# A change to a kernel

A Trainium2 kernel in Tile. Each change is traced through the code before it is run; then its result is given, and at the end why.

## The inputs

From the reference program:

~~~python
D_MODEL = 1024
BATCH = 1
SEQ = 512
DEPTH = 2
GRID_W = 64
CTX_LEN = 256
EPS = 1e-6
D_LRU = D_MODEL // 4
LRU_HEADS = 4
LRU_HEAD_DIM = D_LRU // LRU_HEADS
CONV_W = 4
LRU_C = 8.0
MLA_V = 64
MLA_NOPE = 64
MLA_ROPE = 32
MLA_QK = MLA_NOPE + MLA_ROPE
D_MLA = D_MODEL // 2
MLA_HEADS = D_MLA // MLA_V
Q_RANK = 3 * D_MODEL // 8
KV_RANK = D_MODEL // 4
ROPE_FREQS = MLA_ROPE // 4
ROPE_BASE = 10000.0
D_POOL = D_MODEL // 4
POOL_WINDOWS = (2, 4, 8, 16)
POOL_GROUPS = len(POOL_WINDOWS)
POOL_GROUP_DIM = D_POOL // POOL_GROUPS
D_MIX = D_LRU + D_MLA + D_POOL
IN_SPLITS = (D_LRU, 2 * D_LRU, 2 * D_LRU + Q_RANK, 2 * D_LRU + Q_RANK + KV_RANK,
             2 * D_LRU + Q_RANK + KV_RANK + MLA_ROPE)
D_IN = IN_SPLITS[-1] + D_POOL
D_FF = 4 * D_MODEL
Q_BLOCK = 128
kernel_name = "hybrid_rglru_mla_pool_diffusion_block"
F32 = jnp.float32
~~~

The reference program's inputs, by name, type and shape:

~~~text
x: float32 [1, 512, 1024]
c: float32 [1, 1024]
ctx: float32 [1, 256, 1024]
c_ctx: float32 [1024]
w_mod: float32 [2, 1024, 6144]
b_mod: float32 [2, 6144]
g_norm1: float32 [2, 1024]
g_norm2: float32 [2, 1024]
w_in: float32 [2, 1024, 1440]
conv_w: float32 [2, 4, 256]
conv_b: float32 [2, 256]
lru_w_a: float32 [2, 2, 4, 64, 64]
lru_b_a: float32 [2, 2, 256]
lru_w_x: float32 [2, 2, 4, 64, 64]
lru_b_x: float32 [2, 2, 256]
lru_lambda: float32 [2, 2, 256]
g_q_lat: float32 [2, 384]
w_uq: float32 [2, 384, 768]
g_kv_lat: float32 [2, 256]
w_ukv: float32 [2, 256, 1024]
g_qn: float32 [2, 96]
g_kn: float32 [2, 96]
w_pool: float32 [2, 4, 64, 64]
pool_scale: float32 [2, 256]
w_out: float32 [2, 1024, 1024]
w_ff1: float32 [2, 1024, 4096]
w_ff2: float32 [2, 4096, 1024]
~~~

## The kernel

This version passes the check below. Parts that the changes do not touch are left out, as marked.

~~~python
from contextlib import ExitStack
import numpy as np
import concourse.bass as bass
import concourse.tile as tile
from concourse import mybir
from concourse._compat import with_exitstack
F32 = mybir.dt.float32
F32R = mybir.dt.float32r
I32 = mybir.dt.int32
BF16 = mybir.dt.bfloat16
AF = mybir.ActivationFunctionType
ALU = mybir.AluOpType
AX = mybir.AxisListType
D = 1024
L = 512
C = 256
T = L + C
GAP = 2
TG = T + GAP
CTX = L + GAP
DEPTH = 2
# ... lines 22 to 27 left out
HEADS = 8
# ... lines 29 to 31 left out
D_FF = 4096
KD = D // 128
W = 776
NSK = 5
FLOW = (
# ... lines 37 to 43 stand in the diff
NGROUP = NCH // GF
# ... lines 45 to 50 stand in the diff
    "tb0 zkr f1 q0 de1 ka0 de0 q1 qz0 ro0 KP0 f1 qz1 q2 sc0 KS0 sc1 KB0 lg0 qz2 QP0 VA0 QP1 lg1 gz0 qe0 lo0 gz1 "
    "QS0 KD0 lo1 VA1 S0 KP1 QS1 S1 S2 KS1 S3 S4 X0 KB1 X1 F0 S5 S6 f1 S7 QP3 QP2 S8 KD1 QS3 X2 S9 QS2 KP2 S10 F1 "
    "S11 f1 F2 S12 X3 KS2 S13 X4 F3 S14 X5 S15 X6 F4 S16 F5 X7 QP5 S17 f1 KB2 F6 S18 S19 S20 QP4 S21 F7 X8 S22 "
    "QS4 VA2 F8 KD2 S23 KP3 VA3 S24 QS5 X9 f1 KS3 S25 X10 S26 S27 F9 X11 F10 F11 S28 E0 X12 S29 S30 QP7 S31 X13 "
    "E1 KB3 F12 f1 S32 S33 QP6 E2 S34 S35 X14 F13 QS6 X15 KD3 S36 E3 S37 E4 F14 f1 F15 S38 QS7 f1 X16 S39 E5 X17 "
# ... lines 56 to 71 left out
EARLY, LATE = (0, 1, 6, 7), (2, 3, 4, 5)
# ... lines 73 to 77 left out
def block_names():
    names = []
    for l in range(DEPTH):
# ... lines 81 to 86 left out
        names += [(l, "out", h, j) for h in range(2) for j in range(KD // 2)]
        names += [(l, "ff1", c) for c in range(NCH)]
        names += [(l, "ff2", g, m) for g in range(NGROUP) for m in range(KD)]
    return names
BLOCKS = block_names()
BLOCK_AT = {n: i for i, n in enumerate(BLOCKS)}
PRM = {}
_n = 0
for _name, _w in (("g1", 8), ("g2", 8), ("cw", 8), ("cb", 2), ("ba", 4), ("bx", 4), ("lam", 4), ("gq", 3), ("gkv", 2),
# ... lines 96 to 99 left out
CST_IDENT, CST_R, CST_SELK, CST_SELQ, CST_KR = 0, 128, 256, 258, 259
NCST = 260
class Weights:
    def __init__(self, K, order, loads, splits):
        self.K, self.order, self.loads, self.splits = K, order, loads, splits
        self.at = self.loaded = self.split = 0
        self.raw, self.parts = {}, {}
        self.asked = []
    def advance(self, at):
        K, nc = self.K, self.K.nc
        while self.loaded < min(len(self.order), at + 1 + self.loads):
            name = self.order[self.loaded]
            raw = K.rawp.tile([128, 1024], F32, tag="raw", name="raw")
            K.load(raw, K.wb[BLOCK_AT[name]])
            self.raw[name] = raw
            self.loaded += 1
        while self.split < min(self.loaded, at + 1 + self.splits):
            name = self.order[self.split]
            if name[1] == "ff1":
                self.split += 1
                continue
            raw = self.raw.pop(name)
            hi = K.wp.tile([128, 1024], F32R, tag="w", name="whi")
            if name[2:] == ("kr",):
                nc.scalar.copy(hi, raw)
                r3, h3 = (t.rearrange("p (k m) -> p k m", k=KD)[:, :, 0:64] for t in (raw, hi))
                nc.vector.tensor_tensor(h3, r3, h3.bitcast(F32), ALU.subtract)
                self.parts[name] = (hi,)
                self.split += 1
                continue
            lo = K.wp.tile([128, 1024], F32R, tag="w", name="wlo")
            nc.scalar.copy(hi, raw)
            nc.vector.tensor_tensor(lo, raw, hi.bitcast(F32), ALU.subtract)
            self.parts[name] = (hi, lo)
            self.split += 1
    def get(self, name):
        if self.order is None:
            self.asked.append(name)
            return (FAKE,) if name[2:] == ("kr",) else (FAKE, FAKE)
        assert self.order[self.at] == name, (self.order[self.at], name)
        self.advance(self.at)
        self.at += 1
        self.loads = 3
        return self.parts.pop(name)
    def get_raw(self, name):
        if self.order is None:
            self.asked.append(name)
            return FAKE
        assert self.order[self.at] == name, (self.order[self.at], name)
        self.loads = 1 if self.order[min(self.at + 4, len(self.order) - 1)][1] == "ff1" else 3
        self.advance(self.at)
        self.at += 1
        return self.raw.pop(name)
class Fake:
    def __getattr__(self, name):
        return self
    def __call__(self, *a, **k):
        return self
    def __getitem__(self, i):
        return self
    def __enter__(self):
# ... lines 161 to 164 left out
class Kernel:
    def __init__(self, tc, args, pools, order):
        self.tc, self.nc = tc, tc.nc
        (self.x0, self.wb, self.pw, self.prm_d, self.cst_d, self.tbl, self.cvec, self.out, self.xd, self.yd, self.kd, self.xp, self.cd, self.xf, self.hd) = args
        (self.cp, self.sp, self.rawp, self.wp, self.tp, self.rowp, self.pp) = pools
        self.w = Weights(self, order, 3, 2)
        self.fill = []
        self.layer = 0
        self.stage_name, self.before, self.within = None, [], []
    def slot(self, name, dt=F32):
        tag = "f" if name in FLOW[self.layer].split() else "s"
        return self.sp.tile([128, W], dt, tag=tag, name=name, bufs=NFLOW if tag == "f" else NSLOT)
    def tiny(self, n, name="ty", tag="ty"):
        return self.tp.tile([128, n], F32, tag=tag, name=name, bufs=16)
    def psA(self, name="pa"):
        return self.pp.tile([128, 1024], F32, tag="A", name=name, bufs=2)
    def psB(self, name="pb"):
        return self.pp.tile([128, 512], F32, tag="B", name=name, bufs=4)
    def par(self, l, name, i=0):
        at, w = PRM[name]
# ... lines 185 to 191 left out
    def move(self, what, out, in_):
        if PLACE[what][self.layer] == "s":
            return self.nc.scalar.copy(out, in_)
# ... lines 195 to 199 left out
        if e == "g":
            return self.nc.gpsimd.tensor_scalar(out, in_, scale, 0.0, ALU.mult, ALU.add)
        return self.nc.vector.tensor_scalar(out, in_, scale, None, ALU.mult)
    def plus(self, what, out, in_, bias):
# ... lines 204 to 217 stand in the diff
        self.tt(name + ".l", lo[:, 0:n], src[:, 0:n], hi[:, 0:n].bitcast(F32), ALU.subtract)
        return hi, lo
    def rsqrt(self, v, n, r=None, sign=1.0):
        nc = self.nc
        ln, y, a, b = (self.tiny(n, f"rs{i}") for i in range(4))
        r = self.tiny(n, "rs4") if r is None else r
# ... lines 224 to 229 left out
    def rsqrt_dve(self, v, n, r=None, sign=1.0):
        nc = self.nc
        i, g = (self.tp.tile([128, n], I32, tag="ty", name=f"ri{j}", bufs=16) for j in range(2))
# ... lines 233 to 235 left out
        for j in range(3):
            a, b = (self.tiny(n, f"rn{k}") for k in range(2))
            o = self.tiny(n, "rn2") if r is None or j < 2 else r
            f = sign if j == 2 else 1.0
            nc.vector.tensor_tensor(a, y, y, ALU.mult)
            nc.vector.scalar_tensor_tensor(b, a, -0.5 * f, v, ALU.mult, ALU.mult)
# ... lines 242 to 247 stand in the diff
            self.tc.keep_in_program_order(ins)
    def stage(self, name, tables=None):
        if self.w.order is None:
            return
        if name == self.stage_name:
            return
        self.stage_name = name
        self.before, self.within = self.within[-8:], []
        if tables:
            self.queue(self.nc.scalar.preload_act_table_set(tables))
            self.before, self.within = self.within, []
    def queue(self, ins):
        for p in self.before:
            self.tc.add_manual_dep(ins.ins, p.name, mybir.DependencyInfo(
                mybir.DependencyClass.NoSync, mybir.DependencyReason.DATA), reason="table set")
        self.within.append(ins.ins)
    def fn(self, out, in_, func, **kw):
        ins = self.nc.scalar.activation(out, in_, func, **kw)
        if self.w.order is not None:
            self.queue(ins)
    def run_fill(self, n=1):
        for _ in range(n):
            if self.fill:
                self.fill.pop(0)()
    def consts(self):
        nc, cp = self.nc, self.cp
        self.cv = cp.tile([128, 16], F32, name="cv")
        self.load(self.cv, self.cvec)
        self.w.advance(-1) if self.w.order is not None else None
        self.cst = cp.tile([128, NCST], F32, name="cst")
        self.prm = cp.tile([128, DEPTH * NPRM], F32, name="prm")
        nc.gpsimd.dma_start(out=self.cst, in_=self.cst_d)
        nc.gpsimd.dma_start(out=self.prm, in_=self.prm_d)
        self.ident = self.cst[:, 0:128]
        self.ones = cp.tile([128, 1], F32, name="ones")
        nc.vector.memset(self.ones, 1.0)
        cs = cp.tile([128, 16], F32, name="cs")
        self.fn(cs, self.cv, AF.Silu)
        self.stage("start", "natural_log_exp_and_others")
# ... lines 287 to 291 left out
        nc.vector.tensor_tensor(self.ct[:, :, 2:4], c3, self.ct[:, :, 0:2].bitcast(F32), ALU.subtract)
    def decay(self, l):
        nc = self.nc
        at = l * NPRM + PRM["lam"][0]
# ... lines 296 to 314 left out
    def mod_block(self, l, g, n, kk):
        nc = self.nc
        hi, lo = self.w.get((l, "mod", g, n, kk))
        if kk == 0:
            self.modps = self.psB("modps")
        ps = self.modps
        for j in range(2):
            for i, w in enumerate((hi, lo)):
# ... lines 323 to 339 left out
    def mod_rows(self, todo):
        nc = self.nc
        raw, acc = {}, {}
        items = [(l, g, h * 8 + i) for l, g, h in todo for i in range(8)]
        def load(at):
            l, g, i = items[at]
            raw[at] = self.rawp.tile([128, 1024], F32, tag="raw", name="modraw")
            self.load(raw[at], self.wb[BLOCK_AT[l, "modt", g * 16 + i]])
        def item(at):
            if self.cb is None:
                self.cb = [self.wp.tile([128, 1024], F32, tag="w", name=f"cb{v}") for v in range(2)]
                for v, c in enumerate(self.cb):
# ... lines 352 to 359 left out
            r = raw.pop(at)
            junk = self.sp.tile([128, 1024], BF16, tag="f", name="junk", bufs=NFLOW)
            nv = streams(l, g)
            for v, c in enumerate(self.cb[:nv]):
                nc.vector.scalar_tensor_tensor(junk, r, 1.0, c, ALU.mult, ALU.mult,
                                               accum_out=acc[l, g][:, v * 16 + i:v * 16 + i + 1])
            if i % 8 == 7:
                h = slice(i - 7, i + 1)
# ... lines 368 to 379 left out
        at = l * NPRM + PRM[f"g{which}"][0]
# ... lines 381 to 386 left out
    def square(self, k, x, n, pool=False):
        nc = self.nc
        def sq_of(o):
            if pool:
                nc.gpsimd.tensor_tensor(o[:, 0:n], x[:, 0:n], x[:, 0:n], ALU.mult)
            else:
                nc.scalar.activation(o[:, 0:n], x[:, 0:n], AF.Square)
# ... lines 394 to 396 left out
        else:
            sq = self.slot("sq")
            sq_of(sq)
            add = nc.vector if k == KD - 1 else self.at("sq.a")
            add.tensor_tensor(self.acc[:, 0:n], self.acc[:, 0:n], sq[:, 0:n], ALU.add)
    def scaled(self, k, x, s, sh, ctx):
        nc = self.nc
        hi, lo = self.slot("xh", F32R), self.slot("xl", F32R)
        if sh is not None:
            nc.gpsimd.tensor_copy(hi[:, L:CTX], sh[:, :, k])
            nc.gpsimd.tensor_tensor(lo[:, L:CTX], sh[:, :, k], hi[:, L:CTX].bitcast(F32), ALU.subtract)
        for v, a, b, e in ((0, 0, 0, L),) + (((1, L, CTX, C),) if ctx else ()):
            sc = s[:, v, k:k + 1]
            nc.scalar.activation(hi[:, b:b + e], x[:, a:a + e], AF.Copy, scale=sc)
            nc.vector.scalar_tensor_tensor(lo[:, b:b + e], x[:, a:a + e], sc, hi[:, b:b + e].bitcast(F32),
                                           ALU.mult, ALU.subtract)
        return hi, lo
    def token_sums(self, sq, cols, ps, at, step, nt, first, last):
        nc = self.nc
        n = cols.shape[1] if self.w.order is not None else 1
        for tt in range(nt):
            o = at + tt * step
            nc.tensor.matmul(ps[:, o:o + n], lhsT=sq[:, tt * 128:(tt + 1) * 128], rhs=cols, start=first, stop=last)
    def norm_sums(self, ctx):
        nc = self.nc
        nt = 6 if ctx else 4
        ps = self.psB("nsum")
        self.token_sums(self.acc, self.ones, ps, 0, 1, nt, True, True)
        v = self.tiny(nt)
        nc.vector.tensor_scalar(v, ps[:, 0:nt], 1.0 / D, EPS, ALU.mult, ALU.add)
        return self.rsqrt(v, nt)
    def spread(self, r, nt):
        nc = self.nc
        out = []
        for a, b in ((0, 4), (4, nt)):
# ... lines 432 to 437 left out
            out.append(ps)
        return out
    def norm_spread(self, r, ctx):
        nc = self.nc
        ps = self.spread(r, 6 if ctx else 4)
        rb = self.slot("rb")
        nc.gpsimd.memset(rb[:, L:CTX], 1.0)
        nc.scalar.copy(rb[:, 0:L], ps[0])
        if ctx:
            nc.scalar.copy(rb[:, CTX:TG], ps[1][:, 0:C])
        return rb
    def gemm_mod(self, ps, w, xs, ctx, hook=None, ks=KORD, shift=True):
        if ctx and not shift:
            segs = [(ps[:, 0:512], slice(0, 512)), (ps[:, CTX:TG], slice(CTX, TG))]
        elif ctx:
            segs = [(ps[:, 0:512], slice(0, 512)), (ps[:, 512:TG], slice(512, TG))]
        else:
            segs = [(ps[:, 256:512], slice(0, 256)), (ps[:, 512:CTX + 256], slice(256, CTX))]
        for at, k in enumerate(ks):
            if at == 4 and hook:
                hook()
            wk = [t[:, k * 128:(k + 1) * 128] for t in w]
            if len(wk) == 1:
                for i in range(2):
                    for p, c in segs:
                        self.nc.tensor.matmul(p, lhsT=wk[0], rhs=xs[k][i][:, c], start=k == 0 and i == 0,
                                         stop=k == KD - 1 and i == 1)
                continue
            self.mm3(wk, xs[k], [(p, slice(0, 128), c) for p, c in segs], k == 0, k == KD - 1)
    def scaled_out(self, ps, ctx, name="t"):
# ... lines 468 to 471 left out
        nc.vector.tensor_tensor(t[:, 0:n], ps[:, o:o + n], self.rb[:, 0:n], ALU.mult)
        return t
    def biased(self, t, dst, ctx, func=AF.Identity):
        nc = self.nc
        nc.scalar.activation(dst[0], t[:, 0:L], func, bias=t[:, L:L + 1])
        if ctx:
            nc.scalar.activation(dst[1], t[:, CTX:TG], func, bias=t[:, L + 1:L + 2])
    def in_tile(self, l, m, ctx, hook=None):
        w = self.w.get((l, "in", m))
        ps = self.psA("inps")
# ... lines 482 to 490 left out
    def lru_conv(self, l, i, t):
# ... lines 492 to 497 left out
        for a, b, e in ((0, 0, L), (CTX, L, C)):
            o = xc[:, b:b + e]
            if PLACE["conv"][l] == "s":
                nc.scalar.activation(o, xp[:, a:a + e], AF.Identity, scale=self.par(l, "cw", i), bias=self.par(l, "cb", i))
            else:
                nc.vector.tensor_scalar(o, xp[:, a:a + e], self.par(l, "cw", i), self.par(l, "cb", i), ALU.mult, ALU.add)
# ... lines 504 to 507 left out
    def lru_gates(self, l, i, xc, xcs, w):
        nc = self.nc
        st = []
        for d in range(2):
            gates = []
            for gate, bias in enumerate(("ba", "bx")):
                ps = self.psA("gps")
                at = ((d * 2 + gate) * 2 + i) * 128
                self.mm3([t[:, at:at + 128] for t in w], xcs,
                         [(ps[:, 0:512], slice(0, 128), slice(0, 512)), (ps[:, 512:T], slice(0, 128), slice(512, T))],
                         True, True)
                g = self.slot("gate")
                self.fn(g[:, 0:T], ps[:, 0:T], AF.Sigmoid, bias=self.par(l, bias, d * 2 + i))
                gates.append(g)
# ... lines 522 to 526 left out
            st.append([d, r, ig, th])
        return st
    def lru_decay(self, l, i, st):
        nc = self.nc
        for s in st:
# ... lines 532 to 535 left out
            nc.scalar.activation(a2[:, 0:T], r[:, 0:T], AF.Square)
            nc.vector.scalar_tensor_tensor(th[:, 0:T], a2[:, 0:T], 1.0, th[:, 0:T], ALU.add, ALU.mult)
    def lru_scan(self, st):
# ... lines 539 to 542 left out
        for d, a, ig, th in st:
# ... lines 544 to 553 left out
            hs.append(h)
# ... lines 555 to 562 left out
    def pool_mix(self, l, i, ps, ctx):
# ... lines 564 to 566 left out
        for v in range(2 if ctx else 1):
# ... lines 568 to 573 left out
            nc.scalar.activation(u[:, 8:8 + e], t[:, b:b + e], AF.Identity, bias=t[:, L + v:L + v + 1])
            inv = self.slot("inv")
            self.load(inv[:, 0:e], self.tbl[1 + i, :, (L if v else 0):(T if v else L)])
            def step(src, lo, hi, s, p0):
                o = self.slot("ps2")
                self.tt("pool", o[p0:128, lo:hi], src[p0:128, lo - s:hi - s], src[p0:128, lo + s:hi + s], ALU.add)
                return o
            s2 = self.slot("ps2")
            self.tt("pool", s2[:, 1:n], u[:, 0:n - 1], u[:, 1:n], ALU.add)
            if i == 0:
                sa, sb = s2, step(s2, 2, n - 1, 1, 64)
            else:
                s4 = step(s2, 2, n - 1, 1, 0)
                sa = step(s4, 4, n - 3, 2, 0)
                sb = step(sa, 8, n - 7, 4, 64)
# ... lines 589 to 594 left out
    def pool_out(self, l, i, mixed, ctx):
        nc = self.nc
        ps = self.psA("plps")
        if i == 0:
            raw = self.rawp.tile([128, 1024], F32, tag="raw", name="pwraw")
# ... lines 600 to 618 left out
        ps = self.psB("lsum")
# ... lines 620 to 666 left out
    def key_rope(self, z, tk):
        nc = self.nc
        low = self.slot("krl")
# ... lines 670 to 674 left out
        ps = self.psB("krs")
# ... lines 676 to 685 left out
    def values(self, l, pp, half, kvn, w, vt):
        nc = self.nc
        ps = self.psA("vps")
# ... lines 689 to 694 left out
        for q in range(2):
            t = self.slot("vt", F32R)
            t4 = t[:, 0:T].rearrange("p (t f d) -> p t f d", t=3, f=4)
            src = ps[:, 0:T].rearrange("p (t f d) -> p t f d", t=3, f=4)[:, :, q * 2:q * 2 + 2, :]
# ... lines 699 to 717 left out
        ps = self.psB("kns")
# ... lines 719 to 762 left out
        ps = self.psB("qs")
# ... lines 764 to 769 left out
    def scores(self, q, k, qt, keys):
        nc = self.nc
        if keys == T:
            ps = self.psA("sc")
            segs = [(ps[:, 0:512], slice(0, 512)), (ps[:, 512:T], slice(512, T))]
        else:
            ps = self.psB("scc")
            segs = [(ps[:, 0:C], slice(L, T))]
        cq = slice(qt * 128, (qt + 1) * 128)
        self.mm3(q, k, [(p, cq, c) for p, c in segs], True, True)
        return ps[:, 0:keys]
    def softmax(self, s, rq, qt, keys):
# ... lines 782 to 785 left out
        self.fn(p[:, 0:keys], p[:, 0:keys], AF.Exp, bias=nb, scale=-1.0, accum_out=den)
# ... lines 787 to 789 left out
    def transposed(self, ps2, keys):
# ... lines 791 to 793 left out
        for kts in pieces:
            ps = self.psB("tp")
            for j, kt in enumerate(range(*kts)):
                if kt % 3 == 0:
                    pt.append((self.slot("pth", F32R), self.slot("ptl", F32R)))
# ... lines 799 to 802 left out
            for a, b in runs:
                kt = kts[0] + a
                hi, lo = pt[kt // 3]
                c = slice((kt % 3) * 256, (kt % 3 + b - a) * 256)
                self.move(f"t.c{kts[0] // 2 + (kts[0] // 2 > 1 or a)}", hi[:, c], ps[:, a * 256:b * 256])
                nc.vector.tensor_tensor(lo[:, c], ps[:, a * 256:b * 256], hi[:, c].bitcast(F32), ALU.subtract)
        return pt
    def weigh(self, h, pt, vt, keys, y, c0):
        nc = self.nc
        odd = h % 2
        ps = self.psB("pv")
        kts = range(6) if keys == T else range(4, 6)
        for kt in kts:
            i = kt if keys == T else kt - 4
            hi, lo = pt[i // 3]
            c = slice((i % 3) * 256, (i % 3 + 1) * 256)
# ... lines 819 to 822 left out
        own = slice(64, 128) if odd else slice(0, 64)
        other = slice(0, 64) if odd else slice(64, 128)
        t = self.slot("pvt")
        self.move("pv.c", t[own, 0:256], ps[other, 0:256])
        nc.vector.tensor_tensor(y[own, c0:c0 + 256], ps[own, 0:256], t[own, 0:256], ALU.add)
    def first_tiles(self):
        nc = self.nc
        s = self.cp.tile([128, 2, 8], F32, name="s0")
        X, self.xs, w, ps = [], [], [], [None, None]
        def half(h):
            for kk in range(4):
                self.mod_block(0, 0, 2 + h, kk)
                if kk == 0:
                    for k in range(h * 4, h * 4 + 4):
                        X.append(self.slot("x"))
# ... lines 838 to 840 left out
            ks = slice(h * 4, h * 4 + 4)
# ... lines 842 to 845 left out
            for k in range(h * 4, h * 4 + 4):
                self.xs.append(self.scaled(k, X[k], s, None, True))
        half(0)
        for i in range(2):
            w.append(self.w.get((0, "in", f"lx{i}")))
# ... lines 851 to 854 left out
        ct = self.rowp.tile([16, 128], F32, tag="rt", name="ct", bufs=2)
        nc.vector.tensor_copy(ct, pt[0:16, 0:128])
        nc.gpsimd.dma_start(out=self.cd.rearrange("v (k j) -> (v k) j", j=128), in_=ct)
        half(1)
        for i in range(2):
            for k in range(4, KD):
                self.gemm_mod(ps[i], w[i], self.xs, True, None, range(k, k + 1), False)
                if (i, k) == (0, NSK):
                    r = self.norm_sums(True)
                self.mod_block(0, 0, i, k - 4)
        self.rb = self.norm_spread(r, True)
        ts = [self.slot("t") for _ in range(2)]
        for p, t in zip(ps, ts):
            for a, b in ((0, L), (CTX, TG)):
                nc.vector.tensor_tensor(t[:, a:b], p[:, a:b], self.rb[:, a:b], ALU.mult)
# ... lines 870 to 872 left out
        nc.vector.tensor_tensor(st[:, :, 2:4], sh, st[:, :, 0:2].bitcast(F32), ALU.subtract)
        for k in range(KD):
# ... lines 875 to 879 left out
    def first_bias(self, w, ts, st):
        nc = self.nc
        pb = self.psB("bias")
        for i in range(2):
            for k in range(KD):
                for j in range(2):
                    nc.tensor.matmul(pb[0:4, i * 128:(i + 1) * 128], lhsT=st[:, k, :],
                                     rhs=w[i][j][:, k * 128:(k + 1) * 128],
                                     start=(k == 0 and j == 0), stop=(k == KD - 1 and j == 1))
        row = self.slot("row")
        nc.scalar.copy(row[0:4, 0:256], pb[0:4, 0:256])
# ... lines 891 to 895 left out
        for i, t in enumerate(ts):
            nc.vector.tensor_tensor(t[:, L:CTX], pt[:, i * 4:i * 4 + 2], b[:, i * 2:i * 2 + 2], ALU.add)
    def mixer(self, l):
        nc = self.nc
        self.layer = l
        last = l == DEPTH - 1
        ctx = not last
        n = T if ctx else L
        nt = 6 if ctx else 4
        ps, z, xc, xcs, mixed, gates, hs, ts = {}, {}, {}, {}, {}, {}, {}, {}
        vt, wp, st, qn, ys, soft, pts, one = {}, {}, {}, {}, {}, {}, {}, {}
        seq = [(h, j) for h in range(HEADS) for j in ((0, 1, 2) if ctx else (0, 1))]
        def tile_in(name):
            if name in ("lx0", "lx1") and l == 0:
                if name == "lx0":
                    one["first"] = self.first_tiles()
                    ts.update(enumerate(one["first"][1]))
                return
            hook = None
            if name == "lx1":
                def hook():
                    self.rb = self.norm_spread(one["r"], True)
            wide = name[:2] in ("lx", "kv", "kr")
            ps[name] = self.in_tile(l, name, ctx or wide, hook)
            if name == "lx0":
                one["r"] = self.norm_sums(True)
        def bias(i):
            if l == 0:
                self.first_bias(*one["first"])
        def out(i):
            if l:
                ts[i] = self.scaled_out(ps.pop(f"lx{i}"), True)
        def conv(i):
            xc[i] = self.lru_conv(l, i, ts.pop(i))
            xcs[i] = self.split("xc", xc[i], T)
# ... lines 931 to 934 left out
        def gate(i):
            self.stage(f"sig{l}")
            if i == 0:
                one["gw"] = self.w.get((l, "gate"))
# ... lines 939 to 947 left out
        def decay(i):
            self.stage(f"exp{l}")
# ... lines 950 to 959 left out
        def scan(i):
            self.stage(f"sqrt{l}")
            hs[i] = self.lru_scan(gates.pop(i))
        def lru_out(i):
            self.stage(f"gelu{l}")
            self.spill(l, i, self.lru_out(hs.pop(i), z["lg", i], n), n)
        def keys(p):
            wp[p] = self.w.get((l, "pair", p))
            st[p] = {"sq": self.key_part(l, p, one["kvn"], wp[p], one["kx"])}
# ... lines 969 to 974 left out
        def query(h):
            st[h // 2]["q", h % 2], st[h // 2]["sq", h % 2] = self.query_part(h, qn, wp[h // 2], ctx)
        def query_scale(h):
            st[h // 2]["r", h % 2] = self.query_scale(st[h // 2].pop(("sq", h % 2)), ctx, h < 2)
        def values(i):
            if i == 0:
                one["vw"] = self.w.get((l, "v"))
            self.values(l, i // 2, i % 2, one["kvn"], one["vw"], vt)
        def score(i):
            self.stage(f"att{l}", "natural_log_exp_and_others")
            h, j = seq[i // 2]
# ... lines 986 to 989 left out
        def turn(i):
            pts[i] = self.transposed([soft.pop(2 * i), soft.pop(2 * i + 1)], C if seq[i][1] == 2 else T)
        def weigh(i):
            h, j = seq[i]
# ... lines 994 to 996 left out
        def fill(k):
            if not last:
                self.run_fill(k)
        parts, wo, pss = {}, {}, {}
        segs = [(slice(0, 512), slice(0, 512)), (slice(512, T), slice(512, T))][:2 if ctx else 1]
        streams = ((0, 0, L), (1, L, C))[:2 if ctx else 1]
        def y_part(k):
            if k not in parts:
# ... lines 1005 to 1009 left out
                parts[k] = self.split("y" if k in LATE else "ye", y, n)
            return parts[k]
        def project(h, m, ks):
            half = (EARLY, LATE)[h]
            if (h, m) not in pss:
                if m % 2 == 0:
                    wo[h] = self.w.get((l, "out", h, m // 2))
                pss[h, m] = self.psA("wo"), wo[h]
            acc, w = pss[h, m]
            for k in ks:
                i = m % 2 * 4 + half.index(k)
                wk = [t[:, i * 128:(i + 1) * 128] for t in w]
                self.mm3(wk, y_part(k), [(acc[:, a], slice(0, 128), b) for a, b in segs], k == half[0], k == half[-1])
        def add_to(h, i, src):
# ... lines 1024 to 1026 left out
            self.load(x[:, 0:n], src[m, :, 0:n])
# ... lines 1028 to 1032 left out
        def early(i):
# ... lines 1034 to 1036 left out
        def late(m):
            project(1, m, LATE[:-1])
        steps = {"bi": bias, "ot": out, "cv": conv, "tb": tables, "pm": pool, "ga": gate, "kn": kv_norm, "ka": kv_apply,
                 "po": pool_out, "de": decay, "ro": rope, "qz": q_z, "qe": q_eps, "gz": gelu_z, "sc": scan, "lo": lru_out,
                 "KP": keys, "KS": key_sums, "KB": key_scale, "KD": key_done, "QP": query, "QS": query_scale,
                 "VA": values, "S": score, "X": turn, "F": weigh, "E": early, "L": late, "f": fill}
        for token in ORDER[l].split():
            if token in MIX_TILES:
                tile_in(token)
            elif token[0] == "z":
# ... lines 1047 to 1050 left out
        fill(len(self.fill))
        ff = self.ff = FeedForward(self, l)
        for i in range(KD):
# ... lines 1054 to 1056 left out
            elif (1, i) not in pss:
                project(1, i, LATE)
            ff.stream(i, add_to(1, i, self.xp[l]))
    def mod_items(self, l, g):
        items = []
        for nn in (nn for nn in range(4) if not by_rows(l, g, nn // 2)):
            for kk in range(4):
                items.append(lambda nn=nn, kk=kk: self.mod_block(l, g, nn, kk))
        return items
    def run(self):
        nc = self.nc
        self.mod, self.cl, self.cb = {}, {}, None
        self.consts()
        for g in (1, 2):
            self.fill += self.mod_items(0, g)
        self.fill += self.mod_rows([(0, g, h) for g in (1, 2) for h in range(2) if (g, h) != (2, 1) and by_rows(0, g, h)])
        self.mixer(0)
        self.fill += self.mod_rows([(0, 2, 1)] + [(1, g, h) for g in range(3) for h in range(2)])
        self.ff.run()
        self.mixer(1)
        self.ff.run()
class FeedForward:
    def __init__(self, K, l):
        self.K, self.nc, self.l = K, K.nc, l
        self.last = l == DEPTH - 1
        self.ctx = not self.last
        self.n = T if self.ctx else L
        self.nh = self.n // 2
        self.n1 = self.nh + 2
        self.s, self.sh = K.norm_scale(l, 2)
        self.xq = [None] * (KD // 2)
        self.z, self.h = {}, {}
# ... lines 1089 to 1095 stand in the diff
    def stream_ops(self, blocks, n, q):
        nc, sub = self.nc, ALU.subtract
        b11, b12, b21, b22 = blocks
        def part(p, src):
            q[p] = self.K.slot("xq", F32R)
            self.parts(q[p][:, 0:n], q[p][:, n:2 * n], src)
        t = {}
        for ps in ((5, 6), (7, 4)):
            s = self.K.slot("tt")
            for i, p in enumerate(ps):
                t[p] = s[:, i * n:(i + 1) * n]
        part(1, b11)
        part(2, b21)
        nc.gpsimd.tensor_tensor(t[5], b12, b11, sub)
        nc.gpsimd.tensor_tensor(t[6], b22, t[5], sub)
        part(6, t[6])
        part(5, t[5])
        nc.gpsimd.tensor_tensor(t[7], b22, b12, sub)
        nc.gpsimd.tensor_tensor(t[4], b21, t[6], sub)
# ... lines 1115 to 1157 stand in the diff
            nc.scalar.activation(z[:, c:c + e], x[:, t:t + e], AF.Copy, scale=self.s[:, v, m:m + 1])
        gap = z[:, 0:2 * self.n1].rearrange("p (h c) -> p h c", h=2)[:, :, self.nh:self.n1]
        sh = self.sh[:, :, m].unsqueeze(1) if self.ctx else self.sh[:, 0, m:m + 1].unsqueeze(1)
        nc.gpsimd.tensor_copy(gap, sh.to_broadcast([128, 2, 2]))
        K.square(m, x, self.n)
        if i % 2:
            j = i // 2
            n1 = self.n1
            z1, z2 = self.z.pop(j), self.z.pop(j + KD // 2)
# ... lines 1167 to 1175 stand in the diff
        rb = K.slot("rb")
        gap = rb[:, 0:2 * self.n1].rearrange("p (h c) -> p h c", h=2)[:, :, self.nh:self.n1]
        nc.gpsimd.memset(gap, 1.0)
        for c, e, v, t in self.pieces(2):
            nc.scalar.copy(rb[:, c:c + e], ps[v][:, t - v * L:t - v * L + e])
        self.rb = rb
    def load_hidden(self, c):
        K, n = self.K, self.n
        z = K.slot("hz")
        K.load(z[:, 0:n], K.hd[self.l, c, :, 0:n])
        hi, lo = K.slot("hh", F32R), K.slot("hl", F32R)
        self.parts(hi[:, 0:n], lo[:, 0:n], z[:, 0:n])
        self.h[c] = hi, lo
    def second(self, g, m):
        K, nc = self.K, self.nc
        w = K.w.get((self.l, "ff2", g, m))
        ps = K.psA("f2")
        segs = [(ps[:, 0:512], slice(0, 128), slice(0, 512))]
        if self.ctx:
# ... lines 1195 to 1201 stand in the diff
            nc.vector.scalar_tensor_tensor(x[:, a:a + e], ps[:, a:a + e], gate[:, v, 8 + m:9 + m], x[:, a:a + e],
                                           ALU.mult, ALU.add)
        if g + 1 < NGROUP:
            return
        if self.last:
            nc.sync.dma_start(out=K.out[m], in_=x[:, 0:L])
        else:
            K.xs[m] = K.scaled(m, x, K.s1, K.sh1, True)
            K.square(m, x, T)
            nc.gpsimd.dma_start(out=K.xd[m], in_=x[:, 0:L])
    def run(self):
        K = self.K
        fills = len(K.fill)
        early = min(fills, 20)
# ... lines 1216 to 1241 stand in the diff
            K.load(self.x[m][:, 0:self.n], K.xf[self.l, m, :, 0:self.n])
        ticks = (NGROUP - 1) * KD
        for g in range(NGROUP):
            for i, m in enumerate(KORD):
                if g + 1 == NGROUP and i == 0 and not self.last:
                    K.s1, K.sh1 = K.norm_scale(self.l + 1, 1)
                    K.xs = [None] * KD
                self.second(g, m)
                if g + 1 < NGROUP:
                    self.load_hidden(GROUPS[g + 1][i])
                    fill(early + (fills - early) * (g * KD + i + 1) // ticks)
            for c in GROUPS[g]:
# ... lines 1254 to 1297 stand in the diff
    global _ORDER
    if _ORDER is None:
        k = Kernel(FAKE, (FAKE,) * 15, (FAKE,) * 7, None)
        k.run()
        _ORDER = k.w.asked
    return _ORDER
@with_exitstack
# ... lines 1305 to 1312 stand in the diff
    pp = ctx.enter_context(tc.tile_pool(name="ps", bufs=2, space=bass.MemoryType.PSUM))
    dp = ctx.enter_context(tc.tile_pool(name="dram", bufs=1, space=bass.MemoryType.DRAM))
    xd = dp.tile([KD, 128, L], F32, name="xd")
    yd = dp.tile([DEPTH, 4, 128, T], F32, name="yd")
    kd = dp.tile([DEPTH, NPAIR, 2, T], F32, name="kd")
    xp = dp.tile([DEPTH, KD, 128, T], F32, name="xp")
    cd = dp.tile([2, D], F32, name="cd")
    xf = dp.tile([DEPTH, KD, 128, T], F32, name="xf")
    hd = dp.tile([DEPTH, NCH, 128, T], F32, name="hd")
    k = Kernel(tc, args + (xd, yd, kd, xp, cd, xf, hd), (cp, sp, rawp, wp, tp, rowp, pp), weight_order())
    k.run()
def _tables():
# ... lines 1325 to 1338 left out
    for i, w in enumerate(WINDOWS):
# ... lines 1340 to 1357 left out
def _layout(i):
# ... lines 1359 to 1361 left out
    for l in range(DEPTH):
# ... lines 1363 to 1371 left out
        for m in MIX_TILES:
# ... lines 1373 to 1378 left out
            wb[BLOCK_AT[l, "in", m]] = _rows(cols, KD)
        gate = wb[BLOCK_AT[l, "gate"]]
        for d in range(2):
            for g, name in enumerate(("lru_w_a", "lru_w_x")):
# ... lines 1383 to 1394 left out
        for h, ks in enumerate((EARLY, LATE)):
            rows = np.concatenate([i["w_out"][l][k * 128:(k + 1) * 128] for k in ks])
            for j in range(KD // 2):
                wb[BLOCK_AT[l, "out", h, j]] = np.concatenate(
                    [_rows(rows[:, m * 128:(m + 1) * 128], 4) for m in KORD[2 * j:2 * j + 2]], axis=1)
        for c in range(D_FF // 128):
            wb[BLOCK_AT[l, "ff1", c]] = _rows(i["w_ff1"][l][:, c * 128:(c + 1) * 128], KD)
        for g, cs in enumerate(GROUPS):
            rows = np.concatenate([i["w_ff2"][l][c * 128:(c + 1) * 128] for c in cs])
            for m in range(KD):
                wb[BLOCK_AT[l, "ff2", g, m]] = _rows(rows[:, m * 128:(m + 1) * 128], GF)
# ... lines 1406 to 1414 left out
        put("cb", i["conv_b"][l])
# ... lines 1416 to 1426 left out
    x0 = np.zeros((KD, 128, T), np.float32)
    x0[:, :, :L] = i["x"][0].T.reshape(KD, 128, L)
    x0[:, :, L:] = i["ctx"][0].T.reshape(KD, 128, C)
    cvec = np.stack([i["c"][0].reshape(KD, 128), i["c_ctx"].reshape(KD, 128)], axis=-1).transpose(1, 0, 2).reshape(128, 16)
# ... lines 1431 to 1433 left out
def kernel(**inputs):
# ... lines 1435 to 1440 left out
    for name, a in _layout({k: np.asarray(v) for k, v in inputs.items()}):
        arrays[f"in_{name}_dram"] = a
        args.append(nc.dram_tensor(f"in_{name}_dram", a.shape, _mybir.dt.from_np(a.dtype), kind="ExternalInput").ap())
    args.append(nc.dram_tensor("out_0_dram", (KD, 128, L), F32, kind="ExternalOutput").ap())
# ... lines 1445 to 1449 left out
~~~

## The check

Each version is built for the chip and then run in the instruction-level simulator with its race detector on. The run must end, and the outputs must be finite and agree with the reference within bounds. A version can fail by a data race, a semaphore race, a deadlock, NaN or inf, wrong values, a read of memory that it has not written, or a refusal by the build. The simulator fills memory that was never written with NaN and refuses most reads of bytes that still belong to an earlier tile. Tile gives a tile its slot at its first write; tiles of one tag take their slots in the order in which the code first writes them, while other ready work may be reordered; a deadlock over slots is found when the kernel is built.

## Change 1, to the kernel above

~~~diff
--- before.py
+++ after.py
@@ -37,7 +37,7 @@
     "a2 acc gate inv knsq latn lsq mix p ps2 pth ptl pvt qlh qll rb t th u yh ylru z xz ya yb rr hz xr tt",
     "a2 gate latn lsq lxp mxl p ps2 pth ptl pvt qlh qll row sq t th u yl ylru z xz ya yb rr hz xr tt",
 )
-NSLOT, NFLOW = 29, 18
+NSLOT, NFLOW = 29, 17
 NCH = D_FF // 128
 UNITS = NCH // 2
 GF = 8
@@ -45,6 +45,7 @@
 GROUPS = tuple(tuple(u + h * UNITS for u in range(g * GF // 2, (g + 1) * GF // 2) for h in range(2)) for g in range(NGROUP))
 KORD = tuple(j + h * KD // 2 for j in range(KD // 2) for h in range(2))
 FIRST, LATER = (1, 2, 6, 5, 7), (3, 4)
+SUMS, HIGH, LOW = 7, 6, 5
 MIX_TILES = ("lx0", "lx1", "pu0", "pu1", "kv0", "kv1", "kr", "q0", "q1", "q2", "lg0", "lg1")
 ORDER = (
     "lx0 lx1 ot1 f2 bi0 ot0 pu0 cv0 cv1 pm0 f1 pu1 ga0 f2 kv0 f4 po0 f1 pm1 kv1 zkv0 zkv1 f4 ga1 kr po1 f1 kn0 "
@@ -204,14 +205,16 @@
         if PLACE[what][self.layer] == "s":
             return self.nc.scalar.activation(out, in_, AF.Identity, bias=bias)
         return self.nc.vector.tensor_scalar(out, in_, bias, None, ALU.add)
-    def mm3(self, lhs, rhs, segs, first, last):
+    def mm3(self, lhs, rhs, segs, first, last, pin=False):
         nc = self.nc
         (lh, ll), (rh, rl) = lhs, rhs
         passes = ((lh, rh), (lh, rl), (ll, rh))
         for i, (a, b) in enumerate(passes):
             for ps, ca, cb in segs:
-                nc.tensor.matmul(ps, lhsT=a[:, ca], rhs=b[:, cb],
-                                 start=first and i == 0, stop=last and i == 2)
+                ins = nc.tensor.matmul(ps, lhsT=a[:, ca], rhs=b[:, cb],
+                                       start=first and i == 0, stop=last and i == 2)
+                if pin:
+                    self.pin(ins)
     def split(self, name, src, n):
         hi, lo = self.slot(name + "h", F32R), self.slot(name + "l", F32R)
         self.move(name + ".h", hi[:, 0:n], src[:, 0:n])
@@ -242,6 +245,9 @@
             nc.vector.scalar_tensor_tensor(o, b, 1.5 * f, y, ALU.add, ALU.mult)
             y = o
         return y
+    def pin(self, ins):
+        if self.w.order is not None:
+            self.tc.keep_in_program_order(ins)
     def load(self, out, in_):
         ins = self.nc.sync.dma_start(out=out, in_=in_)
         if self.w.order is not None:
@@ -1089,7 +1095,11 @@
         self.rb = None
         self.pieces = lambda g: [(0, self.nh, 0, 0), (self.nh + g, L - self.nh, 0, self.nh)] + (
             [(L + g, C, 1, L)] if self.ctx else [])
-        self.jobs = [Hidden(self, u) for u in range(UNITS)]
+        jobs = [Hidden(self, u) for u in range(UNITS)]
+        self.uses = []
+        for job, prev in zip(jobs + [None], [None] + jobs):
+            new = [(job, p) for p in FIRST] if job else []
+            self.uses += new[:1] + ([(prev, p) for p in LATER] if prev else []) + new[1:]
     def parts(self, hi, lo, src):
         self.nc.scalar.copy(hi, src)
         self.nc.vector.tensor_tensor(lo, src, hi.bitcast(F32), ALU.subtract)
@@ -1115,43 +1125,26 @@
         part(7, t[7])
         part(3, b22)
         part(4, t[4])
-    def weight_ops(self, names, w):
-        nc, K = self.nc, self.K
-        a, t = [], {}
-        def part(p, src):
-            w[p] = K.wp.tile([128, 1024], F32R, tag="w", name="wo")
-            self.parts(w[p][:, 0:512], w[p][:, 512:1024], src)
-        def begin():
-            for name in names:
-                r = K.w.get_raw(name)
-                a.extend([r[:, 0:512], r[:, 512:1024]])
-            for ps in ((7, 6), (3,)):
-                s = K.rawp.tile([128, 512 * len(ps)], F32, tag=f"ws{len(ps)}", name="ws", bufs=1)
-                for i, p in enumerate(ps):
-                    t[p] = s[:, i * 512:(i + 1) * 512]
-            nc.vector.tensor_tensor(t[7], a[0], a[2], ALU.subtract)
-            nc.gpsimd.dma_start(out=a[2], in_=a[3], accum_op=ALU.add)
-            part(1, a[0])
-        def second():
-            nc.vector.tensor_tensor(t[6], a[2], a[0], ALU.subtract)
-            part(6, t[6])
-        def third():
-            nc.vector.tensor_tensor(t[3], a[1], t[6], ALU.subtract)
-            part(7, t[7])
-        return [begin, lambda: part(2, a[1]), second, lambda: part(5, a[2]), third, lambda: part(3, t[3]),
-                lambda: part(4, a[3])]
+    def stage(self, at):
+        K, nc = self.K, self.nc
+        for lead, step in ((SUMS + 1, "begin"), (SUMS, "sums"), (HIGH, "high"), (LOW, "low")):
+            i = at + lead
+            if 0 <= i < len(self.uses):
+                job, p = self.uses[i]
+                if step != "begin" or p == 1:
+                    getattr(job, step)(p)
     def product(self, ps, p, w, n, start):
         for k in range(KD // 2):
             wh, wl = (w[p][:, h * 512 + k * 128:h * 512 + (k + 1) * 128] for h in range(2))
             xh, xl = self.xq[k][p][:, 0:n], self.xq[k][p][:, n:2 * n]
             for j, (a, b) in enumerate(((wh, xh), (wh, xl), (wl, xh))):
-                self.nc.tensor.matmul(ps, lhsT=a, rhs=b, start=start and k == 0 and j == 0,
-                                      stop=k == KD // 2 - 1 and j == 2, skip_group_check=True)
+                ins = self.nc.tensor.matmul(ps, lhsT=a, rhs=b, start=start and k == 0 and j == 0,
+                                            stop=k == KD // 2 - 1 and j == 2, skip_group_check=True)
+                if k == 0 and j == 0:
+                    self.K.pin(ins)
     def stream(self, i, x):
         K, nc = self.K, self.nc
         m = KORD[i]
-        if i == 0:
-            self.head = list(self.jobs[0].prep)
         nc.gpsimd.dma_start(out=K.xf[self.l, m, :, 0:self.n], in_=x[:, 0:self.n])
         z = self.z[m] = K.slot("xz")
         for c, e, v, t in self.pieces(2):
@@ -1167,9 +1160,8 @@
             q = self.xq[j] = {}
             self.stream_ops((z1[:, 0:n1], z1[:, n1:2 * n1], z2[:, 0:n1], z2[:, n1:2 * n1]), n1, q)
         if i >= KD - 2:
-            for step in self.head[:4 if i == KD - 2 else None]:
-                step()
-            del self.head[:4]
+            for at in range(-SUMS - 1, -3) if i == KD - 2 else range(-3, 0):
+                self.stage(at)
     def norm_spread(self, r):
         K, nc = self.K, self.nc
         ps = K.spread(r, self.n // 128)
@@ -1195,7 +1187,7 @@
             segs.append((ps[:, 512:T], slice(0, 128), slice(512, T)))
         for j, c in enumerate(GROUPS[g]):
             wk = [t[:, j * 128:(j + 1) * 128] for t in w]
-            K.mm3(wk, self.h[c], segs, j == 0, j == GF - 1)
+            K.mm3(wk, self.h[c], segs, j == 0, j == GF - 1, j == 0)
         x = self.x[m]
         gate = K.mod[self.l, 2].rearrange("p (v j) -> p v j", v=2)
         for v, a, e in ((0, 0, L), (1, L, C))[:2 if self.ctx else 1]:
@@ -1216,26 +1208,26 @@
         def fill(upto):
             while fills - len(K.fill) < upto:
                 K.run_fill()
-        prev = None
-        for i, job in enumerate(self.jobs + [None]):
-            nxt = list(self.jobs[i + 1].prep) if i + 1 < len(self.jobs) else (
-                [lambda c=c: self.load_hidden(c) for c in GROUPS[0]] if job else [])
-            seq = [(job, p) for p in FIRST] if job else []
-            late = [(prev, p) for p in LATER] if prev else []
-            seq = seq[:1] + late + seq[1:]
-            for at, (jb, p) in enumerate(seq):
-                jb.do(p)
-                if i == 0 and p == 6:
-                    r = K.norm_sums(self.ctx)
-                if i == 0 and p == 7:
-                    self.norm_spread(r)
-                upto = -(-len(nxt) // (len(seq) - at))
-                for step in nxt[:upto]:
-                    step()
-                del nxt[:upto]
-            if job:
-                fill(early * (i + 1) // UNITS)
-            prev = job
+        later, groups = [], list(GROUPS[0])
+        for at, (job, p) in enumerate(self.uses):
+            job.mm(p)
+            self.stage(at)
+            if p == FIRST[-1]:
+                fill(early * (job.u + 1) // UNITS)
+            now, later = later, []
+            job.evacuate(p, later)
+            for step in now:
+                step()
+            if job.u == 0 and p == 6:
+                r = K.norm_sums(self.ctx)
+            if job.u == 0 and p == 7:
+                self.norm_spread(r)
+            if job.u == UNITS - 1 and p in (1, 2, 6, 5):
+                for c in groups[:2]:
+                    self.load_hidden(c)
+                del groups[:2]
+        for step in later:
+            step()
         self.x = {}
         for m in KORD:
             self.x[m] = K.slot("xr")
@@ -1254,44 +1246,76 @@
                 del self.h[c]
 class Hidden:
     def __init__(self, ff, u):
-        self.ff, self.u, self.w = ff, u, {}
-        self.prep = ff.weight_ops([(ff.l, "ff1", c) for c in (u, u + UNITS)], self.w)
-    def do(self, p):
+        self.ff, self.u, self.w, self.src = ff, u, {}, {}
+    def begin(self, p):
         ff, K, nc = self.ff, self.ff.K, self.ff.nc
+        a = self.a = []
+        for c in (self.u, self.u + UNITS):
+            r = K.w.get_raw((ff.l, "ff1", c))
+            a.extend([r[:, 0:512], r[:, 512:1024]])
+        self.src = {1: a[0], 2: a[1], 4: a[3], 5: a[2]}
+        self.sum(7, a[0], a[2])
+        nc.gpsimd.dma_start(out=a[2], in_=a[3], accum_op=ALU.add)
+    def sum(self, p, a, b):
+        K = self.ff.K
+        t = self.src[p] = K.rawp.tile([128, 512], F32, tag="ws", name="ws", bufs=4)
+        K.pin(K.nc.vector.tensor_tensor(t, a, b, ALU.subtract))
+    def sums(self, p):
+        a = self.a
+        if p == 6:
+            self.sum(6, a[2], a[0])
+        elif p == 3:
+            self.sum(3, a[1], self.src[6])
+    def high(self, p):
+        K = self.ff.K
+        self.w[p] = K.wp.tile([128, 1024], F32R, tag="w", name="wo")
+        K.pin(K.nc.scalar.copy(self.w[p][:, 0:512], self.src[p]))
+    def low(self, p):
+        K, w = self.ff.K, self.w[p]
+        K.pin(K.nc.vector.tensor_tensor(w[:, 512:1024], self.src[p], w[:, 0:512].bitcast(F32), ALU.subtract))
+    def mm(self, p):
+        ff, K = self.ff, self.ff.K
         n = ff.n1
         if p == 1:
             self.bank = K.psA("f1")
-            self.ya, self.yb = K.slot("ya"), K.slot("yb")
-        b1, b3 = self.bank[:, 0:n], self.bank[:, 512:512 + n]
         if p == 2:
             self.other = K.psB("f1")
-        ps = {2: self.other[:, 0:n] if p == 2 else None, 5: b3, 3: b3}.get(p, b1)
-        ff.product(ps, p, self.w, n, p in (1, 2, 5))
-        half = slice(0, n), slice(n, 2 * n)
+        b1, b3 = self.bank[:, 0:n], self.bank[:, 512:512 + n]
+        self.ps = {2: self.other[:, 0:n] if p == 2 else None, 5: b3, 3: b3}.get(p, b1)
+        ff.product(self.ps, p, self.w, n, p in (1, 2, 5))
+    def evacuate(self, p, later):
+        ff, K = self.ff, self.ff.K
+        n, ps = ff.n1, self.ps
+        copy = K.nc.scalar.copy
         if p == 1:
-            nc.scalar.copy(self.ya[:, half[0]], ps)
+            self.ya, self.yb = K.slot("ya"), K.slot("yb")
+        (a0, a1), (b0, b1) = ([y[:, 0:n], y[:, n:2 * n]] for y in (self.ya, self.yb))
+        def op(*a):
+            K.pin(K.nc.vector.tensor_tensor(*a))
+        if p == 1:
+            K.pin(copy(a0, ps))
         elif p == 6:
-            nc.scalar.copy(self.ya[:, half[1]], ps)
+            K.pin(copy(a1, ps))
         elif p == 5:
-            nc.scalar.copy(self.yb[:, half[1]], ps)
+            K.pin(copy(b1, ps))
         elif p == 2:
-            nc.vector.tensor_tensor(self.ya[:, half[0]], ps, self.ya[:, half[0]], ALU.add)
+            op(a0, ps, a0, ALU.add)
         elif p == 7:
-            nc.vector.tensor_tensor(self.yb[:, half[1]], ps, self.yb[:, half[1]], ALU.add)
+            op(b1, ps, b1, ALU.add)
         elif p == 3:
-            nc.vector.tensor_tensor(self.ya[:, half[1]], ps, self.ya[:, half[1]], ALU.add)
-            nc.vector.tensor_tensor(self.ya[:, 0:2 * n], self.ya[:, 0:2 * n], ff.rb[:, 0:2 * n], ALU.mult)
-            self.out(self.u, self.ya)
+            op(a1, ps, a1, ALU.add)
+            op(self.ya[:, 0:2 * n], self.ya[:, 0:2 * n], ff.rb[:, 0:2 * n], ALU.mult)
+            later.append(lambda: self.out(self.u, self.ya))
         else:
-            nc.vector.tensor_tensor(self.yb[:, half[0]], ps, ff.rb[:, half[0]], ALU.mult)
-            nc.vector.tensor_tensor(self.yb[:, half[1]], self.yb[:, half[1]], ff.rb[:, half[1]], ALU.mult)
-            self.out(self.u + UNITS, self.yb)
+            op(b0, ps, ff.rb[:, 0:n], ALU.mult)
+            op(b1, b1, ff.rb[:, n:2 * n], ALU.mult)
+            later.append(lambda: self.out(self.u + UNITS, self.yb))
     def out(self, c, y):
         ff, K, nc = self.ff, self.ff.K, self.ff.nc
         r = K.slot("rr")
         for at, e, v, t in ff.pieces(2):
-            nc.scalar.activation(r[:, t:t + e], y[:, at:at + e], AF.Relu, bias=y[:, ff.nh + v:ff.nh + v + 1])
-        nc.scalar.activation(r[:, 0:ff.n], r[:, 0:ff.n], AF.Square)
+            K.pin(nc.scalar.activation(r[:, t:t + e], y[:, at:at + e], AF.Relu, bias=y[:, ff.nh + v:ff.nh + v + 1]))
+        K.pin(nc.scalar.activation(r[:, 0:ff.n], r[:, 0:ff.n], AF.Square))
         nc.scalar.dma_start(out=K.hd[ff.l, c, :, 0:ff.n], in_=r[:, 0:ff.n])
 _ORDER = None
 def weight_order():
@@ -1305,8 +1329,8 @@
 def hybrid_backbone_kernel(ctx: ExitStack, tc, *args):
     nc = tc.nc
     cp = ctx.enter_context(tc.tile_pool(name="const", bufs=1))
-    sp = ctx.enter_context(tc.tile_pool(name="slots", bufs=47))
-    rawp = ctx.enter_context(tc.tile_pool(name="raw", bufs=5))
+    sp = ctx.enter_context(tc.tile_pool(name="slots", bufs=46))
+    rawp = ctx.enter_context(tc.tile_pool(name="raw", bufs=6))
     wp = ctx.enter_context(tc.tile_pool(name="wts", bufs=10))
     tp = ctx.enter_context(tc.tile_pool(name="tiny", bufs=32))
     rowp = ctx.enter_context(tc.tile_pool(name="rows", bufs=2))
~~~

### Trace

1. Inventory, in the diff's order.
   - `NFLOW` goes 18 to 17 (tag "f").
   - New names `SUMS, HIGH, LOW = 7, 6, 5`.
   - `mm3` gains `pin`. `pin` calls `keep_in_program_order`.
   - `FeedForward.__init__` builds `self.uses`.
   - `weight_ops` is replaced by `stage(at)`.
   - `product` pins its first matmul.
   - `stream` runs stages -8..-1.
   - `second` pins the matmuls of j == 0.
   - `run` walks `uses` in the order mm, stage, evacuate. `load_hidden` moves to the last unit at p in (1, 2, 6, 5).
   - `Hidden` gets begin/sums/high/low/mm/evacuate. Tag "ws" has 4 slots of 2048 bytes.
   - Pool "slots" drops to 46, and pool "raw" rises to 6.

2. Order of `uses`. UNITS is 16. Indices 0..4 are (0,1),(0,2),(0,6),(0,5),(0,7). For u ≥ 1, (u,1) is at 5+7(u-1), followed by (u-1,3),(u-1,4),(u,2),(u,6),(u,5),(u,7). Thus 95=(13,7), 96=(14,1), 97=(13,3), 98=(13,4), 99=(14,2), 100=(14,6), 101=(14,5), 102=(14,7), 103=(15,1), 106=(15,2). The last two are 110=(15,3) and 111=(15,4). There are 112 entries, seven per unit, none lost.

3. Is every name written before it is read? For p=1, `begin` runs 8 ahead and sets `src` for 1, 2, 4, 5 and 7. `sums(6)` and `sums(3)` run 7 ahead and `high` 6 ahead, so each precedes its reader. (u,3) comes after (u,6), so `self.src[6]` exists. `begin` of unit u+1 replaces only its own object's `a`. The accumulating DMA overwrites a[2] after `self.sum(7, a[0], a[2])` reads it, and `sums(6)` reads a[2] later; Tile tracks both. This closes.

4. PSUM. The bank of unit u opens at (u,1) and ends at (u,4), overlapping one neighbour: two "A" tiles for `bufs=2`. With n1 = 386, b3 is 512:898, inside the second bank. Groups start at p = 1, 2 and 5, in b1, `other` and b3 respectively, which are three separate banks, so no `start` clears another group's bits. p=6 and p=7 add onto b1. The copy of b1 after p=6 must therefore finish before the matmuls of p=7 write b1. No value fault here.

5. Space. "raw" goes from 5·4096+4096+2048 = 26624 to 6·4096+4·2048 = 32768 bytes, which is +6144. The slots give back 3104, so the net is +3040 bytes. The const and tiny totals depend on lines left out, so a total cannot be formed.

6. Tag "s" around the end of the units. `xq` holds 28 of 29 slots, and in layer 1 `rb` holds the 29th. After (15,1) four `xq` slots fall free, and two `load_hidden` calls need four (hh, hl twice). The same holds after p = 2, 6 and 5. Tag "f" then holds at most two ya/yb pairs, some hz and rr, plus rb and the `junk` of the fills in layer 0; 17 is enough there.

7. Tag "w" has 10 slots, and `high(p)` takes one per use, six uses ahead. Is it ever blocked? `stage(at)` is emitted before `job.evacuate(p, later)`. On ScalarE, `K.pin(K.nc.scalar.copy(self.w[p][:, 0:512], self.src[p]))` for use at+6 is therefore pinned ahead of the pinned evacuation copy of use at. If k slots serve the uses, high(at+6) needs use at+6-k to be released. With k ≥ 6 that is use at or earlier, whose matmuls are already emitted and need no later evacuation. With k smaller, a later matmul must finish first.

8. What else holds "w"? In layer 0, `self.fill += self.mod_rows([(0, 2, 1)] + ...)` gives 7·8 = 56 items, and `early` is 20. The items read `self.cb`, two [128,1024] F32 tiles of tag "w". After unit 13, 20·14//16 = 17 items are done, so item 18, in the middle of a half of eight, comes at index 102 and reads the same pair. No reset of `cb` is printed, and one in mid-half would fit nothing printed. So k = 8 in steady layer 0, and first trips are fine: stages -8..-1 take six slots.

9. The last unit. `begin(15)` runs in stage(95) and calls `get_raw` for ff1 15 and 31. In `get_raw`, `self.order[min(self.at + 4, ...)]` is now an ff2 name, so `self.loads` = 3. `advance` then splits up to at+1+2. For block 31 this covers the first two ff2 names, each with `whi` and `wlo`. Four "w" tiles are first written ahead of high(101), and they are read only in `second`, after index 111. Hence in layer 0 k = 10-2-4 = 4.

10. Walk with k = 4.
    - high(101) needs 97 released. mm(97)=(13,3) in b3 waits for the copy of use 94, already pinned earlier. Passes.
    - high(102) needs 98=(13,4), which waits for the VectorE evacuation of 95; that is ahead of low(101). Passes.
    - high(103) needs 99=(14,2), in its own bank. Passes.
    - high(104) needs 100=(14,6), which waits for the copy of 96, pinned before stage(97). Passes.
    - high(105) needs 101=(14,5), in b3. Passes.
    - high(106), in stage(100), needs 102=(14,7). The ten slots are cb 2, ff2 4, and uses 102, 103, 104, 105.
    
    mm(102) writes b1 of unit 14 and must wait for `K.pin(copy(a1, ps))` of use 100. That copy is emitted in evacuate(100), after high(106) on the same engine, and both are pinned.

11. The cycle: the high(106) copy waits for the slot of w[7] of unit 14; that slot waits for mm(102); mm(102) waits for the copy of b1 at use 100; that copy waits for high(106) by program order. Could an ff2 tile leave early? No, `second` comes after all uses, and its first matmuls are pinned too. Could the ff2 tiles be written later than high(106)? No, tiles of one tag are first written in code order. Before the change nothing on ScalarE was pinned here, so the evacuation could go first.

12. Layer 1 has no fills left. If `cb` is released, k = 6 there, and high(106) needs only use 100, whose matmuls stand ahead. That run alone would close.

13. Weighing. Values, PSUM groups and "s" slots close. The slot cycle at index 100 of layer 0 holds on every schedule that honours the pins, and it would be met while building, before any simulation. The uncertainty is the lifetime of `cb` in omitted lines and the exact force of `keep_in_program_order`. The forecast is a deadlock over the "w" slots, found by the build.

Verdict before the run: it deadlocks (chance of passing: 14 in 100).

### Result

The version deadlocked.

~~~text
DeadlockException: Deadlock detected!
Tile wo_7060 (needed by I-7061, InstTensorCopy from kernel.py::1272) is waiting for a slot of tag 'w' of pool 'wts' (bufs=10); all of that tag's slots are held by cb0_1666, cb1_1667, whi_7025, whi_7031, wlo_7026, wlo_7032, wo_6967, wo_6991, wo_7007, wo_7038.
If the tiles on a line above must be live at the same time, raise bufs= for their tag or give some of them another tag.
  line 1469, in kernel: with _tile.TileContext(nc, schedule_with_timeline_sim=True) as tc:
~~~

## Trying a fix

Step 9 is right about the pressure; steps 10 and 11 place the stop too late. The holders are `cb0_1666`, `cb1_1667`, four ff2 tiles (`whi_7025`, `wlo_7026`, `whi_7031`, `wlo_7032`) and four weights. `begin` of unit 15, in stage(95), splits the ff2 blocks, so `wo_7038` is high(101) and `wo_7060`, the next, is high(102). The `wo` holders are uses 98 to 101. Which wait keeps use 98 is not printed.

The change's `high`, pinned six uses ahead, needs more than four slots; the `else 3` lookahead in `get_raw` takes four for weights that only `second` reads. A repair must keep those tiles out until the units end. Stopping the lookahead costs no memory; raising `bufs` would, and reordering the evacuation would leave four slots.

~~~diff
--- before.py
+++ after.py
@@ -148,5 +148,5 @@
             return FAKE
         assert self.order[self.at] == name, (self.order[self.at], name)
-        self.loads = 1 if self.order[min(self.at + 4, len(self.order) - 1)][1] == "ff1" else 3
+        self.loads = 1 if self.order[self.at + 1][1] == "ff1" else 0
         self.advance(self.at)
         self.at += 1
~~~

`get_raw` of block 31 now loads nothing beyond itself, and a block that is not loaded is not split. With `cb` live, eight "w" slots serve the uses to the end, as in the units that the build already passed. The first `get` in `second` loads and splits its own block, then restores three. Fewer "raw" tiles are held too. Layer 1 and the pinned matmuls of `second` remain untested. Chance of passing: 77 in 100.

The patched version passed the check.

The run confirms that without early ff2 conversions the program builds and runs to correct outputs; it was not run on a chip. It cures the fault and keeps all of the change, giving up the early load of the first three ff2 blocks and the early conversion of the first two. "A repair must keep those tiles out until the units end" is too strong: after the last `high`, in stage(105), they no longer take its slots, and the message also offers more `bufs` or another tag. The run does not show which wait kept use 98.

## Why change 1 failed

The rule, from the code and the message: tiles read only after the uses must not be first written so early that `high` is left with fewer slots than its pinned lead of six uses needs; four were too few. Before the change the same early split stood in `get_raw`, but the weight copies went through `parts` without a pin, so ScalarE and VectorE work that was ready could go ahead of them.

On a chip. The build stops while the instructions are being ordered, so no program exists and nothing reaches a chip.

The trace in hindsight. The forecast of a deadlock was right. Steps 8 and 9 decided it by counting the `cb` pair and the early ff2 tiles. Step 10's "high(102) needs 98=(13,4) ... Passes" is false for this build, since the tile order puts the stop there. Its held set "uses 102, 103, 104, 105" and the cycle of step 11 through `copy(a1, ps)` of use 100 were not reached, nor were step 10's passes for high(103) to high(105). Step 13's claim that the slot cycle at index 100 holds on every schedule is false too: the message puts the stop at high(102), in stage(96). The message settles the doubt about `cb`: it was live. Step 11 rested on an assumed force of the pins. Step 12, on layer 1 of the failing version, is not tested alone; the patched version passed with both layers.

To carry over. When a change pins instructions and writes tiles several uses ahead, count every other live tile of that tag throughout the phase and at its end, prefetches for the next phase included, and compare what is left with the lead.
